# A change to a kernel

A Trainium2 kernel in raw Bass. Each change is traced through the code before it is run; then its result is given, and at the end why.

## The inputs

From the reference program:

~~~python
D_MODEL = 1024
BATCH = 1
SEQ = 256
DEPTH = 2
D_FF = 2816
EPS = 1e-6
NSA_HEADS = 8
NSA_KV_GROUPS = 2
HEAD_DIM = 64
NSA_WIDTH = NSA_HEADS * HEAD_DIM
KV_WIDTH = NSA_KV_GROUPS * HEAD_DIM
CMP_BLOCK = 32
CMP_STRIDE = 16
CMP_HIDDEN = 128
SLC_BLOCK = 64
RATIO = SLC_BLOCK // CMP_STRIDE
SLC_TOP_N = 16
WINDOW = 512
Q_BLOCK = 128
FORCE_BONUS = 1e4
CONV_WIDTH = 512
CONV_K = 3
IN_SIZES = (NSA_WIDTH, 3 * NSA_HEADS, KV_WIDTH, KV_WIDTH, KV_WIDTH, KV_WIDTH,
            KV_WIDTH, KV_WIDTH, CONV_WIDTH, CONV_WIDTH, CONV_WIDTH)
IN_COLS = sum(IN_SIZES)
IN_SPLITS = tuple(int(s) for s in np.cumsum(IN_SIZES)[:-1])
MIX_OUT = NSA_WIDTH + CONV_WIDTH
RWKV_HEAD = 64
RWKV_HEADS = D_MODEL // RWKV_HEAD
DECAY_LORA = 64
AAA_LORA = 64
GATE_LORA = 128
LNX_EPS = 64e-5
DEPTH_2 = 1
MEM_LEN = 256
SSD_HEADS = 16
SSD_HEAD_DIM = 64
SSD_INNER = SSD_HEADS * SSD_HEAD_DIM
SSD_GROUPS = 4
SSD_STATE = 128
SSD_CONV = 4
SSD_CHUNK = 128
ATT_HEADS = 16
ATT_HEAD_DIM = 64
KV_RANK = 256
def setup_inputs(seed=0):
    out = dict(first_inputs(seed))
    for name, value in second_inputs(seed + 1).items():
        if name != "x":
            out[name + "_2"] = value
    for name, value in third_inputs(seed + 2).items():
        if name != "x":
            out[name + "_3"] = value
    return out
def setup_inputs(seed=0):
    import zlib
    import numpy as np
    out = dict(_drawn_inputs(seed))
    spreads = {}
    factors = {'gla_b_gate_3': 3.42, 'gla_norm_3': 35.028, 'kv_norm_3': 23.006, 'swa_sinks_3': 64.0}
    for name, (base, spread) in spreads.items():
        noise = np.random.default_rng([zlib.crc32(name.encode()), seed]).standard_normal(out[name].shape)
        drawn = base * np.exp(spread * noise) if base else spread * noise
        out[name] = __import__('jax').numpy.asarray(drawn.astype(out[name].dtype))
    for name, factor in factors.items():
        out[name] = (out[name] * factor).astype(out[name].dtype)
    return out
~~~

## The kernel

This version passes the check below. Parts that the changes do not touch are left out, as marked.

~~~python
import itertools
from contextlib import ExitStack
import numpy as np
import concourse.bass as bass
from concourse import mybir
P = 128
D = 1024
FF = 2816
NF = FF // P
T1 = 256
T3 = 272
NPAR = 2
# ... lines 13 to 81 left out
    cos, sin, turn = np.ones((P, T3), np.float32), np.zeros((P, T3), np.float32), np.zeros((P, P), np.float32)
# ... lines 83 to 94 left out
def bc(ap, *shape):
    full = list(ap.shape) + list(shape)
    for _ in shape:
        ap = ap.unsqueeze(len(ap.shape))
    return ap.broadcast_to(full)
# ... lines 100 to 107 left out
class Line:
    def __init__(self, e, own):
        self.e, self.own, self.n, self.top = e, own, 0, {}
    def wait_ge(self, h, v):
        if self.top.get(id(h), 0) < v:
            self.top[id(h)] = v
            self.e.wait_ge(h, v)
    def mark(self, inst):
        inst.then_inc(self.own, 1)
        self.n += 1
    def turn(self):
        self.wait_ge(self.own, self.n)
    def tt(self, o, a, b, op):
        return self.e.tensor_tensor(o, a, b, op)
# ... lines 122 to 125 left out
    def stt(self, o, a, s, b, op0, op1):
        return self.e.scalar_tensor_tensor(o, a, s, b, op0, op1)
# ... lines 128 to 135 left out
    def mm3(self, o, a, b, first=True, final=True, loose=False):
        self.mm(o, a[0], b[0], first, False, loose)
        self.mm(o, a[0], b[1], False, False, loose)
        return self.mm(o, a[1], b[0], False, final, loose)
# ... lines 140 to 143 left out
class Weights:
    def __init__(self, K):
        self.K, self.units = K, []
# ... lines 147 to 152 left out
        self.his, self.before, self.last = [], [], {}
    def add(self, *aps, spare=None, at=()):
        first, at = len(self.units), list(at)
        for i, ap in enumerate(aps):
            w, key = first + i, self.nring % NHI
            if i in at:
                key = id(spare), at.index(i) % len(spare)
                self.his.append(spare[key[1]])
            else:
                self.his.append(self.hi_[:, key * UNIT:(key + 1) * UNIT])
                self.nring += 1
            self.before.append(self.last.get(key))
            self.last[key] = w
            self.units.append(ap)
        return first
    def views(self, w):
        r = w % NRAW * UNIT
        return self.his[w], self.lo_[:, r:r + UNIT]
    def col(self, w, k):
        return [x[:, k * P:(k + 1) * P] for x in self.views(w)]
    def load(self, sp, start, end=None):
        for w in range(start, len(self.units) if end is None else end):
            if w >= NRAW:
                sp.wait_ge(self.done, w - NRAW + 1)
            r = w % NRAW * UNIT
            sp.e.dma_start(self.raw[:, r:r + UNIT], self.units[w]).then_inc(self.landed[w % NRAW], 16)
    def hi(self, act, upto):
        for w in range(self.at_act, min(upto, len(self.units))):
# ... lines 181 to 184 left out
            act.act(self.views(w)[0], self.raw[:, r:r + UNIT], ACT.Copy).then_inc(self.cvh, 1)
# ... lines 186 to 189 left out
        hi, lo = self.views(w)
        return e.tt(lo, self.raw[:, r:r + UNIT], hi.bitcast(F32), ALU.subtract)
    def lo(self, dve, upto):
        for w in range(self.at_dve, min(upto, len(self.units))):
            if w % 3 != 2:
                self.low(dve, w).then_inc(self.cvl, 1)
            self.at_dve = w + 1
# ... lines 197 to 201 left out
    def need(self, pe, w):
        if w % 3 == 2:
            pe.wait_ge(self.cvp, w // 3 + 1)
        else:
            pe.wait_ge(self.cvl, w - w // 3 + 1)
    def used(self, w):
        return self.done, w + 1
class K:
    def __init__(self, nc, ctx, d, out):
# ... lines 211 to 214 left out
        self.W = Weights(self)
# ... lines 216 to 232 left out
        self.banks = ctx.enter_context(nc.psum_tensor("ps", [P, 8, 512], F32))
        self.ps = [self.banks[:, i, :] for i in range(8)]
# ... lines 235 to 284 left out
        self.K = K
# ... lines 286 to 289 left out
        K, W = self.K, self.K.W
# ... lines 291 to 307 left out
        K, late = self.K, self.asked
# ... lines 309 to 325 left out
        self.K, self.prev, self.ol = K, prev, K.sem("out")
# ... lines 327 to 341 left out
class Norm:
    def __init__(self, K, T, mult, add, bank, sq=None):
        self.K, self.T, self.mult, self.add, self.bank = K, T, mult, add, bank
        self.sq = K.sq if sq is None else sq
        self.sum, self.var, self.rs, self.spr = [K.sig(n, 1) for n in ("nsum", "nvar", "nrs", "nspr")]
# ... lines 347 to 349 left out
    def sums(self, pe, parts, first=True, final=True):
        K, ps = self.K, self.K.ps[self.bank]
        last = len(parts) - 1
        for i, (k, ready) in enumerate(parts):
            pe.wait_ge(*ready)
# ... lines 355 to 359 left out
    def variance(self, dve, over=None, then=None):
        ps = self.K.ps[self.bank]
# ... lines 362 to 369 left out
        t.then_inc(self.var.h, 1)
# ... lines 371 to 373 left out
    def power(self, pool):
        half = self.K.c("half")
        pool.wait_ge(*self.var(0))
# ... lines 377 to 380 left out
        K = self.K
# ... lines 382 to 385 left out
class RmsExit:
    BANK = 6
    def __init__(self, K, T, down, gain, j, half, over=None, sq=None):
        self.K, self.T, self.down, self.over = K, T, down, over
# ... lines 390 to 394 left out
        down.early = self.early
    def early(self, pe, n):
# ... lines 397 to 405 left out
        K, T = self.K, self.T
# ... lines 407 to 412 left out
        K, T = self.K, self.T
# ... lines 414 to 431 left out
        K, T = self.K, self.T
# ... lines 433 to 439 left out
class LayerExit:
    def __init__(self, K, T, down, n, half):
        self.K, self.T, self.down, self.n = K, T, down, n
# ... lines 443 to 449 left out
        K, T = self.K, self.T
# ... lines 451 to 462 left out
        K, T = self.K, self.T
# ... lines 464 to 467 left out
    def dve(self, dve):
        K, T = self.K, self.T
# ... lines 470 to 477 left out
        for k in range(8):
            y = K.yT[:, k, 0:T]
            dve.stt(y, self.mean[:, 0:T], -1.0 / D, y, ALU.mult, ALU.add).then_inc(self.yc.h, 1)
# ... lines 481 to 490 left out
    def upd_act(self, act, k):
        K, T = self.K, self.T
        act.wait_ge(*self.yn(k))
        act.act(K.xT[:, k, 0:T], K.yT[:, k, 0:T], ACT.Identity,
                bias=K.col(f"ln{self.n}_b_2", k)).then_inc(self.xa.h, 1)
    def upd_dve(self, dve, k):
        K, T = self.K, self.T
        dve.wait_ge(*self.norm.spr(0))
        y = K.yT[:, k, 0:T]
        dve.stt(y, y, K.col(f"ln{self.n}_g_2", k), self.norm.out, ALU.mult, ALU.mult).then_inc(self.yn.h, 1)
# ... lines 501 to 503 left out
    def __init__(self, K, T, prev, gain, j, kept=True, led=False, bank=4):
        self.K, self.T, self.prev, self.led = K, T, prev, led
# ... lines 506 to 512 left out
        self.var, self.after = K.small[:, 0:3], 4e-6
    def act(self, act):
        K, T = self.K, self.T
# ... lines 516 to 536 left out
        K, T = self.K, self.T
# ... lines 538 to 552 left out
        K, T = self.K, self.T
# ... lines 554 to 556 left out
        K, T = self.K, self.T
# ... lines 558 to 570 left out
        self.K, self.T, self.prev, self.lead = K, T, lead, lead
# ... lines 572 to 590 left out
        self.K, self.T, self.prev = K, T, prev
        self.hh, self.hl = K.sig("hh", 8), K.sig("hl", 8)
    def act(self, act):
        K, T = self.K, self.T
# ... lines 595 to 601 left out
        K, T = self.K, self.T
# ... lines 603 to 612 left out
class Full:
    def __init__(self, K, T, prev, gain, j=0, parts=True):
        self.K, self.T, self.prev, self.parts = K, T, prev, parts
# ... lines 616 to 624 left out
        K, T = self.K, self.T
# ... lines 626 to 632 left out
    def dve(self, dve):
        K, T = self.K, self.T
# ... lines 635 to 638 left out
        for k in range(9):
            if k < 8:
                dve.wait_ge(*self.prev.x(k))
                dve.stt(K.sq[:, k, 0:T], K.xT[:, k, 0:T], self.gain(k), self.norm.out,
# ... lines 643 to 650 left out
class Down:
    BANKS = (6, 7, 0, 1, 2, 3, 4, 5)
    def __init__(self, K, T, name, src, nk, ready, free=None, spare=()):
        self.K, self.T, self.src, self.nk, self.ready, self.free = K, T, src, nk, ready, free
        self.u = K.W.add(*[K.d[name][j] for j in range(nk)], spare=spare, at=range(nk - len(spare), nk))
        self.after = self.u + nk
        self.ahead = 6 + len(spare)
# ... lines 658 to 685 stand in the diff
    def act(self, act):
        for k in range(self.nk - 3):
            self.K.W.hi(act, min(self.u + k + self.ahead, self.upto(3)))
    def dve(self, dve):
        for k in range(self.nk - 3):
            self.K.W.lo(dve, min(self.u + k + self.ahead, self.upto(3)))
    def pool(self, pool):
        for k in range(self.nk - 3):
            self.K.W.lo_pool(pool, min(self.u + k + self.ahead, self.upto(3)))
class Ffn:
    def __init__(self, K, T, wg, wu, wd, entry, exit_):
        self.K, self.T, self.entry = K, T, entry
# ... lines 698 to 703 left out
        self.down = Down(K, T, wd, K.hf, NF, self.hfl, lambda n: self.mul(NF - 4 + n // 2), K.spare)
# ... lines 705 to 709 left out
    def unit(self, pe, u, ps):
        K, T = self.K, self.T
        K.W.need(pe, u)
        for k in range(8):
            t = pe.mm3(ps[:, 0:T], K.W.col(u, k), [x[:, k, 0:T] for x in K.HL], k == 0, k == 7)
        t.then_inc(K.W.done, 1)
    def pe(self, pe):
        K, T = self.K, self.T
# ... lines 718 to 749 left out
        K, T, W, u = self.K, self.T, self.K.W, self.u
# ... lines 751 to 774 left out
        K, T, W, u = self.K, self.T, self.K.W, self.u
# ... lines 776 to 799 left out
        K, W, u = self.K, self.K.W, self.u
# ... lines 801 to 821 left out
class Param:
    def __init__(self, K, slot, *loads):
        self.K, self.slot, self.loads = K, slot, loads
        self.name = f"par{slot}"
        K.count[self.name] = K.count.get(self.name, 0) + 16 * len(loads)
        self.v = K.count[self.name]
    def view(self, i=0):
        off, w, p0, p1, _ = self.loads[i]
        return self.K.par[p0:p1, self.slot * SLOT + off:self.slot * SLOT + off + w]
    def load(self, pool):
        for i, (_, _, _, _, src) in enumerate(self.loads):
            pool.e.dma_start(self.view(i), src).then_inc(self.K.sem(self.name), 16)
    def have(self):
        return self.K.sem(self.name), self.v
class Mixer:
    def lin(self, pe, u, ps, src, T, ready=None):
        W = self.K.W
        W.need(pe, u)
        for k in range(8):
            if ready:
                pe.wait_ge(*ready(k))
            t = pe.mm3(ps[:, 0:T], W.col(u, k), [x[:, k, 0:T] for x in src], k == 0, k == 7)
        t.then_inc(W.done, 1)
    def first(self, pe, u, banks, src, T, ready):
        W = self.K.W
        for k in range(8):
            pe.wait_ge(*ready(k))
# ... lines 849 to 853 left out
class Nsa(Mixer):
    def __init__(self, K, entry, exit_):
        K.begin()
        self.K, self.entry = K, entry
# ... lines 858 to 862 left out
        self.kp = [buf(2 * T1, 2, T1) for _ in range(2)]
# ... lines 864 to 871 left out
        self.S = buf(16 * T1, 8, 2, T1)
# ... lines 873 to 883 left out
        self.gt, self.gs = K.own("gate", 1), K.own("gsig", 1)
        self.cE, self.c1, self.c1g, self.c2, self.ckv = [K.own(n, 2) for n in ("cE", "c1", "c1g", "c2", "ckv")]
        self.cvt, self.chh, self.chl = [K.own(n, 4) for n in ("cvt", "chh", "chl")]
        self.sc, self.mx, self.ex, self.pr, self.tr, self.pta, self.pv, self.oh, self.ol = [
            K.sig(n, 8) for n in ("scores", "rowmax", "exps", "probs", "turned", "pta", "pv", "oh", "ol")]
        self.down = Down(K, T1, "nsa_out", self.mix, 8, lambda k: self.ol(4 + k) if k < 4 else self.chl(k - 4), spare=spare)
# ... lines 890 to 895 left out
    def pe(self, pe):
        K, W, ps, ev = self.K, self.K.W, self.K.ps, self.ev
        src = K.HL
# ... lines 899 to 905 left out
        t.then_inc(self.gt.h, 1)
# ... lines 907 to 946 left out
        K = self.K
# ... lines 948 to 955 left out
    def scores(self, pe, w):
        K, m, u = self.K, w // 4, w % 4
        nk = P * (m + 1)
# ... lines 959 to 970 left out
        t.then_inc(self.sc.h, 1)
    def few(self, pe):
        K = self.K
# ... lines 974 to 992 left out
    def turn(self, pe, w):
        K, m, u = self.K, w // 4, w % 4
        pe.wait_ge(*self.pr(w))
        if w:
            pe.wait_ge(*self.pta(w - 1))
        else:
            pe.wait_ge(*self.fc(3))
        for r in range(2):
            h, b = 2 * u + r, K.ps[5 + r]
            for x in range(2):
                for c in range(m + 1):
                    at = (x * (m + 1) + c) * P
                    t = pe.tr(b[:, at:at + P], self.S[:, h, x, c * P:(c + 1) * P], K.ident)
        t.then_inc(self.tr.h, 1)
    def values(self, pe, w):
        K, m, u = self.K, w // 4, w % 4
# ... lines 1009 to 1023 left out
    def act(self, act):
        K, W, ps, ev = self.K, self.K.W, self.K.ps, self.ev
        self.entry.act(act)
        for j in range(22):
# ... lines 1028 to 1039 left out
            if j == 1:
                act.wait_ge(*self.gt(0))
# ... lines 1042 to 1076 left out
    def exps(self, act, w):
        m, u = w // 4, w % 4
        nk = P * (m + 1)
# ... lines 1080 to 1095 left out
    def dve(self, dve):
        K, W, ps, ev = self.K, self.K.W, self.K.ps, self.ev
# ... lines 1098 to 1100 left out
        dve.wait_ge(*self.gt(0))
# ... lines 1102 to 1143 left out
        K = self.K
# ... lines 1145 to 1152 left out
        K = self.K
# ... lines 1154 to 1162 left out
        K, z, t = self.K, self.z, self.K.tmp[:, c, 0:T1]
# ... lines 1164 to 1180 left out
    def few_max(self, dve):
        K = self.K
# ... lines 1183 to 1194 left out
        dve.tt(s, s, bc(self.mx3, 15), ALU.subtract).then_inc(self.fx.h, 1)
    def few_probs(self, dve):
# ... lines 1197 to 1207 left out
        dve.tt(s, s, bc(den, 15), ALU.mult).then_inc(self.fp.h, 1)
    def rowmax(self, dve, w):
        K, m, u = self.K, w // 4, w % 4
        nk = P * (m + 1)
        mx, _ = self.st[u]
        m22 = mx.rearrange("p (h x) -> p h x", h=2)
        dve.wait_ge(*self.sc(w))
# ... lines 1215 to 1225 left out
    def probs(self, dve, w):
        m, u = w // 4, w % 4
        nk = P * (m + 1)
# ... lines 1229 to 1241 left out
    def pool(self, pool):
        W = self.K.W
# ... lines 1244 to 1248 left out
        for j in range(22):
            W.lo_pool(pool, self.u + j + 6)
            if j == 2:
                pool.wait_ge(*self.gt(0))
# ... lines 1253 to 1256 left out
class Rwkv(Mixer):
    C0 = float(np.exp(np.float64(-0.5)))
    EVERY, HOPS, NB, NS = 5, 23, 8, 5
    def __init__(self, K, entry, exit_):
        K.begin()
        self.K, self.entry = K, entry
# ... lines 1263 to 1266 left out
        self.pk = Param(K, 0, row("l1_k_k", 0), row("l1_k_a", 1024))
        self.pn = Param(K, 0, row("l1_lnx_g", 0), row("l1_lnx_b", 1024))
# ... lines 1269 to 1271 left out
        self.r, self.k, self.v, self.a, self.lw, self.kk = [v3(2048 * i) for i in range(6)]
        W = 12288
        self.xm = [K.HL, [K.over(f"xm{i}", W + 2048 * i, 8, T1) for i in range(2)], K.HL]
        self.sc = v3(W + 4096)
        flat = lambda v: v.rearrange("p k t -> p (k t)")
        self.xf = [flat(v).rearrange("p (k t) -> p k t", k=8) for v in (self.lw, self.a, self.kk)]
# ... lines 1278 to 1283 left out
        self.T = [s[:, 1536:2048].rearrange("p (i x c) -> p i x c", i=2, x=4) for s in slots]
# ... lines 1285 to 1291 left out
        self.ss = s[:, 0:32].rearrange("p (m h) -> p m h", m=2)
# ... lines 1293 to 1295 left out
        self.var = [s[:, 96 + 8 * i:100 + 8 * i] for i in range(2)]
        sg = K.own
        self.xx, self.xt, self.hh, self.hl, self.xl = [
            sg(*a) for a in (("xx", 8), ("xmt", 24), ("xmh", 24), ("xml", 24), ("xlora", 3))]
        self.l1, self.lt, self.one, self.l2, self.sg = [sg(*a) for a in (
            ("lora1", 3), ("lorat", 3), ("one", 1), ("lora2", 8), ("sigm", 8))]
        self.pd, self.ed, self.ea = [sg(*a) for a in (("proj", 9), ("evd", 6), ("eva", 6))]
        self.kq, self.ks, self.kn, self.kr, self.kd, self.kp = [sg(*a) for a in (
            ("kk", 2), ("kksq", 2), ("kkn", 1), ("kkr", 1), ("keys", 2), ("keysp", 1))]
        self.xb, self.bo = sg("extra", 2), sg("bonus", 2)
        n = self.NB
        names = ("p0", "ex", "vd", "vp", "t0", "ara", "bkd", "s0", "m4", "l0", "tm", "tt", "gt", "ge", "mv", "y0",
                 "ysq", "yvar", "ypow", "y1", "y2")
        (self.p0, self.xe, self.vd, self.vp, self.t0, self.ara, self.bkd, self.s0, self.m4, self.l0, self.tm, self.tt,
         self.gt, self.ge, self.mv, self.y0, self.yq, self.yv, self.yw, self.y1, self.y2) = [sg("kb_" + x, n) for x in names]
        self.lw_, self.wd, self.lp, self.td = [[sg("kb_" + x + str(ln), 20) for ln in range(2)]
                                               for x in ("lw", "wd", "lp", "td")]
        self.ze, self.uu, self.ue, self.ps_ = [sg("kb_" + x, 2 * n) for x in ("ze", "u", "ue", "ps")]
        self.z_, self.st_ = sg("kb_z", 12), sg("kb_st", 12)
        self.tb, self.th, self.tl = [sg("kb_" + x, 4) for x in ("tb", "th", "tl")]
        spare = [K.alias(f"rws{i}", K.Aat + 4 * (2048 + UNIT * i), UNIT)[:, :] for i in range(3)]
        self.down = Down(K, T1, "l1_w_o", K.HL, 8, lambda q: self.tl(q // 2), spare=spare)
# ... lines 1318 to 1322 left out
    def reg(self, buf, i):
        m, _, cs = self.at(i)
        return buf[:, m, cs]
    def heads4(self, buf, i):
        return self.reg(buf, i).rearrange("p (u r j) -> p r u j", u=2, r=2)
    def compact(self, buf, i):
        return self.reg(buf, i).rearrange("p (x j) -> p x j", x=4)
    def lv(self, sig, i, lv):
        return sig[i % 2](i // 2 * 5 + lv)
    def z(self, i, c):
        return self.mv(i) if i < 4 and c == 0 else self.z_(i if i < 4 else 2 * i + c - 4)
# ... lines 1334 to 1345 left out
    def project(self, pe, n, banks, more=None):
        K, W = self.K, self.K.W
        x = self.xm[n]
        for q in range(8):
            w = self.u + 8 * n + q
            W.need(pe, w)
            pe.wait_ge(*self.hl(8 * n + q))
            hi, lo = W.views(w)
            for m in range(2):
                for h in range(2):
                    t = pe.mm3(K.ps[banks + 2 * m + h][:, :], [y[:, q, m * P:(m + 1) * P] for y in x],
# ... lines 1357 to 1364 left out
    def pe(self, pe):
        K, ps = self.K, self.K.ps
# ... lines 1367 to 1370 left out
        lora = p3(self.p1.view(), 8)
# ... lines 1372 to 1375 left out
                t = pe.mm(ps[j][0:w, 0:T1], lora[:, q, c0:c0 + w], self.xf[j][:, q, :], q == 0, q == 7)
            t.then_inc(self.l1.h, 1)
        pe.wait_ge(*self.ed(3))
# ... lines 1379 to 1385 stand in the diff
    def second(self, pe, e):
        j, m, h = 1 - e // 4, e // 2 % 2, e % 2
        wa = self.p2.view()
# ... lines 1389 to 1400 left out
    def pe_hop(self, pe, i, s):
        K, ps = self.K, self.K.ps
        m, hg, cs = self.at(i)
        sl, ln = i % self.NS, i % 2
        l, v = self.reg(self.lw, i), self.heads4(self.v, i)
        if s == 0:
            if i:
                pe.wait_ge(*self.tm(i - 1))
                pe.wait_ge(*self.ge(i - 1))
# ... lines 1410 to 1438 left out
        elif s == 3:
# ... lines 1440 to 1447 left out
            pe.mm(ps[1][:, 0:256], self.lT[:, 2, m * P:(m + 1) * P], self.pg.view(0)[:, cs]).then_inc(self.gt.h, 1)
# ... lines 1449 to 1471 left out
        elif s < 20:
# ... lines 1473 to 1475 left out
            U = self.compact(self.kk, i)
            if n == 0:
                if m or c:
                    pe.wait_ge(*self.mv(i))
# ... lines 1480 to 1488 left out
            elif n == 1:
# ... lines 1490 to 1496 left out
            else:
# ... lines 1498 to 1500 left out
                for u in range(2):
                    for r in range(2):
# ... lines 1503 to 1505 left out
                            pe.mm(out, A4[q, r, u, :], U[q, x, :], False, False, True)
                            pe.mm(out, K4[q, r, u, :], v[q, r, u, :], False, True, True)
# ... lines 1508 to 1514 stand in the diff
                for mm in range(2):
                    at = (2 * q + mm) * P
                    t = pe.tr(b[:, at:at + P], self.r[:, mm, (2 * hg + q) * P:(2 * hg + q + 1) * P], K.ident)
            t.then_inc(self.tb.h, 1)
    def values(self, pe, i):
# ... lines 1520 to 1525 left out
        if i > 1:
            pe.wait_ge(*self.y0(i - 2))
            if i > 5:
                pe.wait_ge(*self.tl(i - 6))
# ... lines 1530 to 1537 left out
        t.then_inc(self.mv.h, 1)
    def upto(self, n):
        return self.u + 5 + (3 * n // 5 if n < 16 else n - 6 if n < 19 else 13 + (n - 19) // 2)
    def act(self, act):
        W = self.K.W
# ... lines 1543 to 1558 left out
        for e in range(8):
# ... lines 1560 to 1564 left out
            if e < 2:
                act.wait_ge(*self.kq(e))
                act.act(self.sc[:, e, :], self.kk[:, e, :], ACT.Square).then_inc(self.ks.h, 1)
            if e == 3:
                act.wait_ge(*self.kn(0))
                act.act(self.ss, self.ss, ACT.Sqrt).then_inc(self.kr.h, 1)
# ... lines 1571 to 1585 left out
    def act_hop(self, act, i, s):
        K, ps, C0 = self.K, self.K.ps, self.C0
        ln, sl = i % 2, i % self.NS
# ... lines 1589 to 1603 left out
        elif s == 3:
            act.wait_ge(*self.gt(i))
            act.act(self.reg(self.lw, i), ps[1][:, 0:256], ACT.Copy).then_inc(self.ge.h, 1)
        elif s in (14, 17):
# ... lines 1608 to 1615 left out
        elif s in (15, 18):
# ... lines 1617 to 1621 left out
        elif s == 20:
            act.wait_ge(*self.y0(i))
            act.act(self.sqs[ln], self.reg(self.r, i), ACT.Square).then_inc(self.yq.h, 1)
# ... lines 1625 to 1629 left out
    def dve(self, dve):
        K, W, T = self.K, self.K.W, T1
# ... lines 1632 to 1647 left out
        for j in range(3):
            for q in range(8):
                t = dve.stt(self.xf[j][:, q, :], xx[:, q, 0:T], K.col("l1_mu", (1, 4, 5)[j] * 8 + q), h[:, q, 0:T],
# ... lines 1651 to 1656 left out
            if q == 3:
                self.evac_dve(dve, 1, self.r)
        self.mix_lo(dve, 23)
# ... lines 1660 to 1666 stand in the diff
        W.lo(dve, self.next + 5)
    def mix_part(self, dve, n):
        K, q = self.K, n % 8
        dve.stt(K.tmp[:, q % 4, 0:T1], K.yT[:, q, 0:T1], K.col("l1_mu", (2, 0, 3)[n // 8] * 8 + q), K.sq[:, q, 0:T1],
# ... lines 1671 to 1674 left out
        K, q = self.K, n % 8
        hi, lo = self.xm[n // 8]
# ... lines 1677 to 1684 left out
    def keys(self, dve):
        W = self.K.W
        h3 = lambda ap: ap.rearrange("p (h j) -> p h j", j=64)
        kkg, kag = self.pk.view(0), self.pk.view(1)
        k, a, kk, sc, ss = self.k, self.a, self.kk, self.sc, self.ss
        dve.wait_ge(*self.ea(1))
        dve.wait_ge(*self.ed(1))
        dve.wait_ge(*self.l1(2))
        dve.wait_ge(*self.pk.have())
        for m in range(2):
            dve.tt(kk[:, m, :], k[:, m, :], kkg, ALU.mult).then_inc(self.kq.h, 1)
        for m in range(2):
            W.lo(dve, self.u + 22 + m)
            dve.wait_ge(*self.ks(m))
            dve.mark(dve.red(ss[:, m, :], h3(sc[:, m, :]), ALU.add))
        dve.turn()
# ... lines 1701 to 1722 stand in the diff
        ln, sl = i % 2, i % self.NS
        T, M4 = self.T[sl], self.M4[sl]
        if s == 0:
            ex = self.ex[ln]
            dve.wait_ge(*self.xe(i))
            dve.wait_ge(*self.kd(m))
            if m:
                dve.wait_ge(*self.kp(0))
# ... lines 1731 to 1734 left out
            for x, (y, e) in enumerate(((self.kk, 0), (self.r, 1), (self.a, 2), (self.k, 2))):
                t = dve.tt(self.vec[ln][:, x, :], self.reg(y, i), ex[:, e, :], ALU.mult)
# ... lines 1737 to 1742 left out
        elif s == 1:
            dve.wait_ge(*self.t0(i))
            dve.cp(self.BK[ln].rearrange("p i u t -> p (i u t)"), ps[1][:, :]).then_inc(self.bkd.h, 1)
        elif s == 2:
# ... lines 1747 to 1751 left out
        elif s == 3:
# ... lines 1753 to 1756 left out
        elif s < 14:
            lv, half = (s - 4) // 2, (s - 4) % 2
            b = self.Lb(i)
            if half == 0:
                dve.wait_ge(*self.lv(self.lw_, i, lv))
                dve.tt(self.compact(self.kk, i), b[:, 0:256].rearrange("p (x c) -> p x c", x=4),
                       bc_mid(K.c("level", lv, 64), 4), ALU.mult).then_inc(self.wd[ln].h, 1)
            else:
# ... lines 1765 to 1767 left out
                dve.tt(T[:, f:2], T[:, f:2], b[:, 256 * f:512].rearrange("p (i x c) -> p i x c", i=2 - f, x=4),
                       ALU.subtract).then_inc(self.td[ln].h, 1)
        elif s in (16, 19):
            c = (s - 16) // 3
            dve.wait_ge(*self.ps_(2 * i + c))
            if m == 0 or c == 0:
                for u in range(2):
                    p = self.Sb(i, 1)[:, 256 + 128 * c + 64 * u:320 + 128 * c + 64 * u]
                    st = self.ST[:, hg, u, :]
                    if m or c:
                        dve.wait_ge(*(self.st(i, 0) if c else self.st(i - 4, 1)))
                        t = dve.stt(st, st, self.pc[sl][:, u, c:c + 1], p, ALU.mult, ALU.add)
                    else:
                        if i == 0:
                            dve.wait_ge(*self.bo(1))
                        t = dve.cp(st, p)
# ... lines 1784 to 1790 stand in the diff
            dve.turn()
            dve.ts(var, var, 1.0 / 64, 64e-5, ALU.mult, ALU.add).then_inc(self.yv.h, 1)
# ... lines 1793 to 1799 stand in the diff
                   K.H[:, 2 * hg:2 * hg + 2, 0:T1].bitcast(F32), ALU.subtract).then_inc(self.tl.h, 1)
    def centre(self, dve, i):
        mu = self.mu[i % 2]
        y = self.reg(self.r, i).rearrange("p (u r j) -> p u r j", u=2, r=2)
# ... lines 1804 to 1809 left out
        for r in range(2):
            t = dve.tt(y[:, :, r, :], p[r], bc(mu[:, :, r], 64), ALU.subtract)
        t.then_inc(self.y0.h, 1)
    def pool(self, pool):
        W = self.K.W
# ... lines 1815 to 1817 left out
        self.p1.load(pool)
        self.p2.load(pool)
        self.entry.pool(pool)
        W.lo_pool(pool, self.u + 18)
        pool.wait_ge(*self.l1(2))
        self.pk.load(pool)
# ... lines 1824 to 1831 stand in the diff
        self.down.pool(pool)
        self.exit.pool(pool)
        W.lo_pool(pool, self.next + 5)
    def pool_hop(self, pool, i, s):
        K = self.K
        m, hg, cs = self.at(i)
        ln, sl = i % 2, i % self.NS
        h3 = lambda ap: ap.rearrange("p (h j) -> p h j", j=64)
        if s == 0:
            if i == 0:
                pool.wait_ge(*K.W.used(self.u + 23))
                pool.wait_ge(*self.ed(3))
                pool.wait_ge(*self.ea(3))
                pool.mark(pool.tt(self.ext[0], self.r[:, 0, :], self.k[:, 0, :], ALU.mult))
                pool.turn()
            pool.wait_ge(*self.vd(i))
            if m:
                pool.wait_ge(*self.kp(0))
            for y in (self.a, self.k):
                t = pool.tt(self.reg(y, i), self.reg(y, i), self.ex[ln][:, 3, :], ALU.mult)
            t.then_inc(self.vp.h, 1)
            if i == 1:
                pool.mark(pool.tt(self.ext[1], self.r[:, 1, :], self.k[:, 1, :], ALU.mult))
            if i < 2:
# ... lines 1856 to 1861 stand in the diff
            pool.mark(pool.tt(Tt, self.M4[sl][:, :, 0, 0:64], bc_mid(K.c("nup"), 4), ALU.mult))
            pool.turn()
            pool.tt(Tt, Tt, bc_mid(K.c("id64"), 4), ALU.add).then_inc(self.tt.h, 1)
        elif s == 20:
            vb = self.reg(self.v, i)
            pool.wait_ge(*self.ps_(2 * i + 1))
            pool.wait_ge(*self.bo(1))
            pool.mark(pool.tt(h3(vb), h3(vb), bc(self.bonus[:, m, 4 * hg:4 * hg + 4], 64), ALU.mult))
            pool.turn()
            pool.wait_ge(*self.pn.have())
# ... lines 1872 to 1879 stand in the diff
            pool.turn()
            pool.mark(pool.tt(y, y, self.reg(self.v, i), ALU.add))
            pool.turn()
            pool.wait_ge(*self.ge(i))
            pool.tt(y, y, self.reg(self.lw, i), ALU.mult).then_inc(self.y2.h, 1)
class Hybrid(Mixer):
    def __init__(self, K, entry, exit_):
        K.begin()
        K.hybrid = self
        self.K, self.entry = K, entry
        d, sg = K.d, K.own
# ... lines 1891 to 1907 left out
        self.S = K.A[:, a3 + 4096:a3 + 6144].rearrange("p (w r t) -> p w r t", w=4, r=2)
# ... lines 1909 to 1911 left out
        self.sel, self.sc = at(a7, 512, a=2), at(a7 + 512, 512, a=2)
# ... lines 1913 to 1929 left out
        self.g0, self.gm, self.gl, self.ge, self.cse, self.csp, self.gld, self.g1, self.gy = [
            sg("hy_" + n, c) for n, c in (("g0", 8), ("gm", 8), ("gl", 8), ("ge", 8), ("cse", 4), ("csp", 4), ("gld", 8),
                                          ("g1", 8), ("gy", 8))]
        self.yz, self.yq, self.ysum, self.yv, self.yw, self.ysp, self.yn, self.yh, self.yl = [
            sg("hy_" + n, c) for n, c in (("yz", 8), ("yq", 8), ("ysum", 1), ("yvar", 1), ("ypow", 1), ("yspr", 2),
                                          ("yn", 8), ("yh", 8), ("yl", 8))]
        self.cq, self.cs, self.cr, self.cw, self.cn, self.ch, self.cl = [sg("hy_" + n, c) for n, c in (
            ("csq", 1), ("csum", 1), ("crec", 1), ("csqrt", 1), ("cn", 2), ("ch", 2), ("cl", 2))]
        self.dssd = Down(K, T1, "w_proj_ssd_2", self.yp, 8, self.yl,
                         free=lambda n: self.yn(3) if n == 5 else self.yn(7) if n == 6 else self.ev(41))
# ... lines 1940 to 1952 left out
        self.down = Down(K, T1, "w_out_2", self.mp, 8, self.ml, free=self.mm, spare=spare)
# ... lines 1954 to 2067 left out
    def group(self, pe, n):
        m, gr = n // 4, n % 4
        tc = slice(m * P, (m + 1) * P)
        G, L, _ = self.gbanks(n)
# ... lines 2072 to 2099 left out
    def y_sums(self, pe):
        K = self.K
        for j in range(8):
            pe.wait_ge(*self.yq(j))
# ... lines 2104 to 2108 left out
    def y_spread(self, pe):
        K = self.K
        pe.wait_ge(*self.yw(0))
# ... lines 2112 to 2116 left out
    def c_sums(self, pe):
# ... lines 2118 to 2121 left out
        t.then_inc(self.cs.h, 1)
# ... lines 2123 to 2165 left out
    def scores(self, pe, w):
        K, m, u = self.K, w // 8, w % 8
        nk = P * (m + 1)
# ... lines 2169 to 2176 left out
    def turn(self, pe, w):
        K, m, u = self.K, w // 8, w % 8
        pe.wait_ge(*self.pr(w))
        if w > 1:
            pe.wait_ge(*self.pta(w - 2))
        else:
            pe.wait_ge(*self.uve(w))
        for r in range(2):
            for c in range(m + 1):
                at = (r * (m + 1) + c) * P
                t = pe.tr(K.ps[4 + w % 2][:, at:at + P], self.S[:, w % 4, r, c * P:(c + 1) * P], K.ident)
        t.then_inc(self.tr.h, 1)
# ... lines 2189 to 2201 left out
    def act(self, act):
# ... lines 2203 to 2207 left out
        for j in range(43):
# ... lines 2209 to 2249 left out
            if 18 < j < 27:
# ... lines 2251 to 2255 left out
                act.act(self.GL[:, n % 2], self.GL[:, n % 2], ACT.Exp).then_inc(self.ge.h, 1)
            if 29 < j < 34:
                for q in (2 * (j - 30), 2 * (j - 30) + 1):
                    act.wait_ge(*self.yz(q))
                    act.act(K.sq[:, q, 0:T1], self.yss[:, q, :], ACT.Square).then_inc(self.yq.h, 1)
# ... lines 2261 to 2327 left out
    def exps(self, act, w):
        nk = P * (w // 8 + 1)
# ... lines 2330 to 2335 left out
    def dve(self, dve):
# ... lines 2337 to 2341 left out
        for j in range(43):
# ... lines 2343 to 2371 left out
            if 19 < j < 28:
                n = j - 20
                dve.wait_ge(*self.ge(n))
# ... lines 2375 to 2392 left out
            if j == 34:
                dve.wait_ge(*self.ysum(0))
                dve.ts(self.nr, ps[2][:, 0:8], 1.0 / 256, 1e-6, ALU.mult, ALU.add).then_inc(self.yv.h, 1)
            if j == 36:
                r = K.rstd[:, 0, 0:T1]
                dve.wait_ge(*self.cs(0))
# ... lines 2399 to 2401 left out
            if j == 37:
                dve.wait_ge(*self.cw(0))
                for q in range(2):
                    dve.wait_ge(*ev(32 + q))
                    c = self.cT[:, q, :]
                    dve.stt(c, c, K.col("kv_norm_w_2", q), K.rstd[:, 0, 0:T1], ALU.mult, ALU.mult).then_inc(self.cn.h, 1)
# ... lines 2408 to 2481 left out
    def decays(self, dve):
        dve.wait_ge(*self.t0(0))
        dve.wait_ge(*self.sp1(0))
        dve.stt(self.dt, self.dt, 0.0, self.scr, ALU.max, ALU.add).then_inc(self.sp2.h, 1)
# ... lines 2486 to 2490 left out
    def conv(self, dve, j):
# ... lines 2492 to 2500 left out
        dve.stt(v, u[:, 0:T1], wc[0], v, ALU.mult, ALU.add).then_inc(self.cv.h, 1)
    def decay(self, dve, n):
        K, m, gr = self.K, n // 4, n % 4
        G, L, _ = self.gbanks(n)
# ... lines 2505 to 2513 left out
    def weigh(self, dve, h):
        dve.wait_ge(*self.ir(h))
        for m in range(2):
            nk = P * (m + 1)
# ... lines 2518 to 2525 left out
    def pick(self, dve):
# ... lines 2527 to 2530 left out
        for m in range(2):
            nk = P * (m + 1)
# ... lines 2533 to 2553 left out
    def rowmax(self, dve, w):
        K, m, u = self.K, w // 8, w % 8
        nk = P * (m + 1)
# ... lines 2557 to 2570 left out
    def probs(self, dve, w):
        nk = P * (w // 8 + 1)
# ... lines 2573 to 2580 left out
    def pool(self, pool):
# ... lines 2582 to 2588 left out
        for j in range(42):
            W.lo_pool(pool, self.u + j + 6)
            if 22 < j < 27:
# ... lines 2592 to 2594 left out
                cs = self.CS[:, gr % 2]
                pool.tt(cs, cs, bc_mid(self.BC[:, 4 + gr, P:T1], 4), ALU.mult).then_inc(self.csp.h, 1)
            if j == 34:
                pool.wait_ge(*self.yv(0))
                pool.tt(self.nr, self.nr, K.c("half").broadcast_to([P, 8]), ALU.pow).then_inc(self.yw.h, 1)
# ... lines 2600 to 2610 left out
class Mem(Mixer):
# ... lines 2612 to 2675 left out
    def scores(self, pe, w):
# ... lines 2677 to 2683 left out
        t.then_inc(self.sc.h, 1)
    def turn(self, pe, w):
        pe.wait_ge(*self.pr(w))
        if w > 1:
            pe.wait_ge(*self.pta(w - 2))
        for c in range(2):
            t = pe.tr(self.K.ps[w % 2][:, c * P:(c + 1) * P], self.S[:, w, c * P:(c + 1) * P], self.K.ident)
        t.then_inc(self.tr.h, 1)
# ... lines 2692 to 2781 left out
    def rowmax(self, dve, w):
        mx, _ = self.st[w]
        dve.wait_ge(*self.sc(w))
# ... lines 2785 to 2807 left out
class Enter3:
# ... lines 2809 to 2814 left out
    def load(self, pool):
        if not self.asked:
            self.pm.load(pool)
        self.asked = True
# ... lines 2819 to 2822 left out
    def dve(self, dve):
        K = self.K
        dve.wait_ge(*self.pm.have())
        dve.cp(K.xT[:, :, T1:T3], p3(self.pm.view(), 8)).then_inc(self.mc.h, 1)
# ... lines 2827 to 2842 left out
class Gla(Mixer):
# ... lines 2844 to 3110 left out
    def rest(self, dve):
# ... lines 3112 to 3116 left out
        dve.tt(self.gk[:, :, T1:T3], bc(en[:, :, T3 - 1], 16), en[:, :, T1:T3], ALU.subtract).then_inc(self.d4.h, 1)
# ... lines 3118 to 3182 left out
class Rope:
# ... lines 3184 to 3186 left out
    def pe(self, pe, j, src, bank):
        pe.wait_ge(*self.qs(j))
        pe.mm(bank[:, 0:T3], self.K.c("turn"), src).then_inc(self.rm.h, 1)
    def pool(self, pool, j, src, t1, cos):
        pool.wait_ge(*self.qs(j))
        pool.tt(t1, src, cos, ALU.mult).then_inc(self.t1.h, 1)
# ... lines 3193 to 3197 left out
class Shared(Mixer):
# ... lines 3199 to 3214 left out
    def pe(self, pe):
        K, W, T = self.K, self.K.W, T3
        for k in range(8):
# ... lines 3218 to 3223 left out
            if k < 7:
                t.then_inc(self.kd.h, 1)
# ... lines 3226 to 3299 left out
class Swa(Mixer):
# ... lines 3301 to 3400 left out
    def scores(self, pe, w):
# ... lines 3402 to 3413 left out
        t.then_inc(self.sc.h, 1)
    def turn(self, pe, w):
        b = self.K.ps[4]
        pe.wait_ge(*self.pr(w))
        if w:
            pe.wait_ge(*self.pta(w - 1))
        else:
            pe.wait_ge(*self.tb(0))
        for r in range(2):
            pe.tr(b[:, r * P:(r + 1) * P], self.row(w)[:, 176 * r:176 * r + P], self.K.ident)
        t = pe.tr(b[0:48, 256:384], self.row(w)[:, P:176], self.K.ident)
        t.then_inc(self.tr.h, 1)
# ... lines 3426 to 3547 left out
    def rowmax(self, dve, w):
# ... lines 3549 to 3551 left out
        dve.wait_ge(*self.sc(w))
# ... lines 3553 to 3562 left out
    def probs(self, dve, w):
# ... lines 3564 to 3568 left out
        dve.tt(s, s, bc(den, 144), ALU.mult).then_inc(self.pr.h, 1)
    def meta_max(self, dve):
# ... lines 3571 to 3581 left out
        dve.tt(self.S2[0:16], self.S2[0:16], bc(mx, 16), ALU.subtract).then_inc(self.m2.h, 1)
    def meta_probs(self, dve):
# ... lines 3584 to 3592 left out
        dve.tt(s, s, bc(den, 16), ALU.mult).then_inc(self.m4.h, 1)
# ... lines 3594 to 3794 left out
~~~

## The check

Each version is built for the chip and then run in the instruction-level simulator with its race detector on. The run must end, and the outputs must be finite and agree with the reference within bounds. A version can fail by a data race, a semaphore race, a deadlock, NaN or inf, wrong values, a read of memory that it has not written, or a refusal by the build. The simulator fills memory that was never written with NaN and refuses most reads of bytes that still belong to an earlier tile.

## Change 1, to the kernel above

~~~diff
--- before.py
+++ after.py
@@ -658,28 +658,40 @@
         self.reach = self.after + (5 if spare else 2)
         self.fin = K.sig("down", 7)
         self.early = None
+        self.order, self.did = range(8), set()
     def upto(self, n):
         return min(self.after + n, self.reach)
     def ps(self, n):
         return self.K.ps[self.BANKS[n]]
     def bank(self, n):
         return self.fin(n) if n < 7 else self.K.W.used(self.u + self.nk - 1)
+    def products(self, pe, k, n):
+        K, T = self.K, self.T
+        K.W.need(pe, self.u + k)
+        pe.wait_ge(*self.ready(k))
+        w = [x[:, n * P:(n + 1) * P] for x in K.W.views(self.u + k)]
+        return pe.mm3(self.ps(n)[:, 0:T], w, [x[:, k, 0:T] for x in self.src], k == 0, k == self.nk - 1)
+    def ahead_of(self, pe, k, banks):
+        for n in banks:
+            self.products(pe, k, n)
+            self.did.add((k, n))
     def pe(self, pe):
         K, T, nk = self.K, self.T, self.nk
         ends = nk > 8
         groups = [range(3)] * ends + [(k,) for k in range(3 * ends, nk - 3)] + [range(nk - 3, nk)]
         for ks in groups:
-            for n in range(8):
+            end = ks[-1] == nk - 1
+            order = range(8) if end else self.order
+            for n in order:
                 if self.free and ks[0] == 0:
                     pe.wait_ge(*self.free(n))
-                if self.early and ks[-1] == nk - 1:
+                if self.early and end:
                     self.early(pe, n)
                 for k in ks:
-                    K.W.need(pe, self.u + k)
-                    pe.wait_ge(*self.ready(k))
-                    w = [x[:, n * P:(n + 1) * P] for x in K.W.views(self.u + k)]
-                    t = pe.mm3(self.ps(n)[:, 0:T], w, [x[:, k, 0:T] for x in self.src], k == 0, k == nk - 1)
-                    if n == 7:
+                    if (k, n) in self.did:
+                        continue
+                    t = self.products(pe, k, n)
+                    if n == order[-1]:
                         t.then_inc(K.W.done, 1)
                     elif k == nk - 1:
                         t.then_inc(self.fin.h, 1)
@@ -1379,7 +1391,12 @@
         pe.wait_ge(*self.ea(3))
         pe.wait_ge(*self.p2.have())
         self.project(pe, 2, 4, lambda q: self.second(pe, q))
+        self.down.order = (2, 3, 4, 5, 6, 7, 1, 0)
         self.ticks(lambda i, s: self.pe_hop(pe, i, s))
+        for n, free in ((6, self.tl(2)), (7, self.y0(6)), (1, self.y0(7))):
+            pe.wait_ge(*free)
+            for k in range(6):
+                self.down.ahead_of(pe, k, (n,))
         pe.wait_ge(*self.tl(3))
         self.down.pe(pe)
         self.exit.pe(pe)
@@ -1508,7 +1525,12 @@
                         t = pe.mm(self.Sb(i, r)[q, 128 + 64 * u:192 + 64 * u], self.M4[sl][q, x, 0, 64:128], U[q, x, :],
                                   False, True, True)
                 t.then_inc(self.ps_.h, 1)
-        elif s == 22 and m:
+        if i == 7 and s in (15, 18, 20, 21):
+            if s == 15:
+                pe.wait_ge(*self.ge(7))
+            for k in {15: (0, 1), 18: (2, 3), 20: (4,), 21: (5,)}[s]:
+                self.down.ahead_of(pe, k, range(2, 6))
+        if s == 22 and m:
             b = self.Sb(i, 0)
             pe.wait_ge(*self.y2(i))
             for q in range(2):
@@ -1660,7 +1682,6 @@
         W.lo(dve, self.u + 21)
         self.keys(dve)
         self.evac_dve(dve, 2, self.v)
-        W.lo(dve, self.u + 29)
         self.ticks(lambda i, s: self.dve_hop(dve, i, s))
         self.down.dve(dve)
         self.exit.dve(dve)
@@ -1701,22 +1722,28 @@
         dve.mark(dve.ts(ss, ss, 1e-12, None, ALU.max))
         dve.turn()
         dve.e.reciprocal(ss, ss).then_inc(self.kn.h, 1)
-        for m in range(2):
-            dve.wait_ge(*self.sg(2 * m + 1))
-            dve.mark(dve.stt(sc[:, m, :], a[:, m, :], -1.0, kag, ALU.add, ALU.mult))
-            W.lo(dve, self.u + 24 + m)
+        self.scaled(dve, 0)
+        self.moved(dve, 0)
+        dve.wait_ge(*self.kr(0))
+        dve.mark(dve.tt(h3(kk[:, 0, :]), h3(kk[:, 0, :]), bc(ss[:, 0, :], 64), ALU.mult))
+        dve.turn()
+        dve.tt(a[:, 0, :], a[:, 0, :], kk[:, 0, :], ALU.mult).then_inc(self.kd.h, 1)
+    def scaled(self, dve, m):
+        dve.wait_ge(*self.sg(2 * m + 1))
+        dve.mark(dve.stt(self.sc[:, m, :], self.a[:, m, :], -1.0, self.pk.view(1), ALU.add, ALU.mult))
+    def moved(self, dve, m):
+        k = self.k
+        dve.turn()
+        dve.mark(dve.stt(k[:, m, :], self.sc[:, m, :], 1.0, k[:, m, :], ALU.add, ALU.mult))
+    def second_keys(self, dve, s):
+        kk = self.kk[:, 1, :].rearrange("p (h j) -> p h j", j=64)
+        if s == 1:
+            self.scaled(dve, 1)
+        elif s == 2:
+            self.moved(dve, 1)
+        else:
             dve.turn()
-            dve.mark(dve.stt(k[:, m, :], sc[:, m, :], 1.0, k[:, m, :], ALU.add, ALU.mult))
-        dve.wait_ge(*self.kr(0))
-        for m in range(2):
-            dve.wait_ge(*self.kq(m))
-            t = dve.tt(h3(kk[:, m, :]), h3(kk[:, m, :]), bc(ss[:, m, :], 64), ALU.mult)
-            if m == 0:
-                dve.mark(t)
-                dve.turn()
-                t = dve.tt(a[:, m, :], a[:, m, :], kk[:, m, :], ALU.mult)
-            t.then_inc(self.kd.h, 1)
-            W.lo(dve, self.u + 26 + m)
+            dve.tt(kk, kk, bc(self.ss[:, 1, :], 64), ALU.mult).then_inc(self.kd.h, 1)
     def dve_hop(self, dve, i, s):
         K, ps = self.K, self.K.ps
         m, hg, cs = self.at(i)
@@ -1784,7 +1811,11 @@
                 t.then_inc(self.st_.h, 1)
             if s == 19:
                 self.centre(dve, i)
-        elif s == 20:
+        if i == 0 and s in (1, 2, 3):
+            self.second_keys(dve, s)
+        if 0 < i < 7 and s == 3:
+            K.W.lo(dve, self.u + 23 + i)
+        if s == 20:
             var = self.var[ln]
             dve.wait_ge(*self.yq(i))
             dve.mark(dve.red(var, self.sqs[ln].rearrange("p (h j) -> p h j", j=64), ALU.add))
@@ -1793,7 +1824,19 @@
         elif s == 21:
             y = self.reg(self.r, i).rearrange("p (h j) -> p h j", j=64)
             dve.wait_ge(*self.yw(i))
-            dve.tt(y, y, bc(self.var[ln], 64), ALU.mult).then_inc(self.y1.h, 1)
+            t = dve.tt(y, y, bc(self.var[ln], 64), ALU.mult)
+            if i < 7:
+                t.then_inc(self.y1.h, 1)
+                return
+            y = self.reg(self.r, i)
+            dve.mark(t)
+            dve.turn()
+            dve.mark(dve.tt(y, y, self.pn.view(0)[:, cs], ALU.mult))
+            dve.turn()
+            dve.mark(dve.tt(y, y, self.reg(self.v, i), ALU.add))
+            dve.turn()
+            dve.wait_ge(*self.ge(i))
+            dve.tt(y, y, self.reg(self.lw, i), ALU.mult).then_inc(self.y2.h, 1)
         elif s == 22 and m:
             dve.wait_ge(*self.th(hg))
             dve.tt(K.L[:, 2 * hg:2 * hg + 2, 0:T1], self.Sb(i, 0)[:, :].rearrange("p (q t) -> p q t", q=2),
@@ -1824,8 +1867,6 @@
         W.lo_pool(pool, self.u + 24)
         pool.wait_ge(*self.l2(7))
         self.pg.load(pool)
-        pool.wait_ge(*self.kd(1))
-        pool.tt(self.a[:, 1, :], self.a[:, 1, :], self.kk[:, 1, :], ALU.mult).then_inc(self.kp.h, 1)
         self.pn.load(pool)
         W.lo_pool(pool, self.u + 29)
         self.ticks(lambda i, s: self.pool_hop(pool, i, s))
@@ -1856,6 +1897,9 @@
                 pool.turn()
                 pool.wait_ge(*self.pg.have())
                 pool.tt(self.ext[i], self.ext[i], self.pg.view(1), ALU.mult).then_inc(self.xb.h, 1)
+            if i == 0:
+                pool.wait_ge(*self.kd(1))
+                pool.tt(self.a[:, 1, :], self.a[:, 1, :], self.kk[:, 1, :], ALU.mult).then_inc(self.kp.h, 1)
         elif s == 3:
             Tt = self.T[sl][:, 1]
             pool.wait_ge(*self.m4(i))
@@ -1872,8 +1916,10 @@
             pool.mark(pool.tt(vb, vb, self.pn.view(1)[:, cs], ALU.add))
             pool.wait_ge(*self.yv(i))
             var = self.var[ln]
+            if i == 7:
+                pool.turn()
             pool.tt(var, var, K.c("half").broadcast_to([P, 4]), ALU.pow).then_inc(self.yw.h, 1)
-        elif s == 21:
+        elif s == 21 and i < 7:
             y = self.reg(self.r, i)
             pool.wait_ge(*self.y1(i))
             pool.mark(pool.tt(y, y, self.pn.view(0)[:, cs], ALU.mult))
~~~

### Trace

1. Hunks in order.
 - Down: adds `order`, `did`, `products`, `ahead_of`; `pe` skips pairs in `did` and moves the `W.done` increment to `order[-1]`.
 - Rwkv.pe: sets `down.order = (2,3,4,5,6,7,1,0)`; after the ticks it runs k=0..5 early for n=6, 7, 1.
 - pe_hop: at i=7, s=15, 18, 20, 21, runs k=0..5 early for n=2..5; `elif s == 22` becomes `if`.
 - dve: removes `W.lo(dve, self.u + 29)`.
 - keys: keeps half m=0, and moves m=1 into `second_keys` at hop 0, s=1, 2, 3.
 - dve_hop: `second_keys`, `K.W.lo(dve, self.u + 23 + i)`, and for i=7 the final y chain with its `y2` increment.
 - pool: the `kp` product moves into hop 0; hop 7 gets a `turn` before `yw` and loses s=21.

2. Which banks do the early products write? `BANKS = (6, 7, 0, 1, 2, 3, 4, 5)`, so n=2..5 are banks 0..3, n=6 is 4, n=7 is 5, n=1 is 7 and n=0 is 6. With EVERY=5 and HOPS=23, hop 7 s=15 falls on tick 50, beside hop 6 s=20. Bank 1 was last written by the `gt` matmul at s=3 and drained by ACT's copy with `ge`; `pe.wait_ge(*self.ge(7))` closes bank 1. The last readers of banks 0, 2 and 3 go through `Lb` and hidden lines, so nothing is claimed for them. The level work ends at DVE s<14, and PE at s=14 onward uses its product.

3. Are the operands ready? `ready(k)` is `tl(k // 2)`. `tl(0)` comes from hop 4 s=22, tick 42; `tl(1)` from tick 47; `tl(2)` from tick 52. Reads are k=0,1 at tick 50, k=2,3 at tick 53, k=4 at tick 55, k=5 at tick 56. Each producer's tick precedes its reader's, and the wait is inside `products`.

4. Are the weights converted? With 24 projection units, `down.u` is u+24. DVE's `K.W.lo(dve, self.u + 23 + i)` for i=1..6 reaches the exclusive bound u+29 at tick 33, which covers k=0..4. Unit k=5 is u+29 itself, first needed at tick 56. Its low part comes from `down.dve` or `down.pool` after their ticks, or from hidden lines. If it fell to DVE, DVE's s=22 would wait on `th(3)`, which follows PE's own s=22 transposes: a cycle. `need` sends w%3==2 to Pool. With Nsa at 22+8 units and three Ffn before Rwkv at 66 each, u would be 228 and 257%3 is 2, so Pool would own it; Pool has no s=21 work for i=7 and does not wait on PE's s=22 in printed lines. The layer totals and ACT's hi conversion of that unit (its slot is a spare) are in hidden lines, so this place stays undecided.

5. Now the `W.done` count. Previously every unit k of a Down had its n=7 product signalled: `if n == 7: t.then_inc(K.W.done, 1)`, eight increments for nk=8. In the new code nk=8 gives `ends` False, so the groups are (0,), (1,), (2,), (3,), (4,) and range(5, 8).
 - `did` after the ticks and the loop after them holds (k, n) for k=0..5 and n=1..7.
 - Groups k=0..4 use `self.order`, whose last entry is 0. Only (k, 0) is not in `did`, so each runs once and increments `done`: five increments.
 - The end group has `end` True, so `order = range(8)` and `order[-1]` is 7. At n=0, k=5, 6, 7 run, without `done`. At n=1..6, k=5 is skipped and k=6, 7 run; k=7 gives `fin`. At n=7, k=5 meets `if (k, n) in self.did: continue`; k=6 and k=7 increment `done`.

6. Does something else signal unit k=5? `ahead_of` calls `products`, discards the returned instruction, and only does `self.did.add((k, n))`. `products` has no `then_inc`. Its (5, 7) call comes from `for k in range(6): self.down.ahead_of(pe, k, (n,))`, followed by no increment. So the Down adds 5 + 2 = 7 to `done`, where its eight units should give 8.

7. Who waits for the missing one? `bank(7)` is `self.K.W.used(self.u + self.nk - 1)`, which is `(done, u + nk)` for the eighth output block. After the last product `done` stands at most at u + nk - 1. The exit bodies are left out, but `bank` is the only printed signal for n=7, since `fin` is limited to n<7. The exit draining bank 5 would wait for a value PE has not raised. The next increment comes from the following layer's units, whose inputs wait through `ready`/entry signals on this exit's x: a cycle.

8. Could a later layer lift `done` past it? Each later unit adds exactly one and each wait counts absolute unit numbers, so the deficit stays for the rest of the program. `sp.wait_ge(self.done, w - NRAW + 1)` also runs one late, and the final Down's `bank(7)` would need a total that no increment reaches. So the shortage cannot heal.

9. `second_keys` and `kp`. DVE hop 0 s=1 writes sc m=1 with a mark, s=2 does `turn` then k m=1, s=3 does `turn`, scales kk and raises `kd` to 2. Pool's hop 0 waits `kd(1)` and raises `kp`. DVE's first wait on `kp` is for m=1, at hop 4, tick 20. DVE's printed s=1 waits on `t0(0)`, and Pool's `vp` is issued before the new wait. No cycle is visible there.

10. `y2` gets seven increments from Pool and the eighth from DVE. DVE's last chain waits `yw(7)`, which Pool issues after its hop 6 s=21 product in the strict FIFO the Trainium skill gives for GpSimd; its wrapper cores may overlap, but the added `pool.turn()` and own marks stand between. In hop 7 that `turn` also covers the `v` write before DVE reads v. Each DVE step on y but the last has a mark and a `turn` after it.

11. Weighing: bank reuse at tick 50 and the k=5 conversion rest partly on hidden lines. The lost `done` increment follows from printed code on every schedule and starves the wait for output block 7 after the Rwkv Down, and the last one in the program as well. The forecast is that the run stops with engines waiting on each other.

Verdict before the run: it deadlocks (chance of passing: 4 in 100).

### Result

The version failed with a data race.

~~~text
RaceCondition: Single-core race (core 0)
WRITE(par_52) without proper synchronization with prior op READ(par_52) which is DVE instruction #789, but this WRITE is only synchronized with DVE instructions through #785. The current op is SDMA packets on SWDGE queue 0 (qPoolDynamic) engines 0,1,2,3,4,5,6,7,8,9,10,11,12,13,14,15 (#12 on engine 0).
Prior Instruction I-8792 : DVE TensorScalarPtr wait:S[s_c1]>=4 out=[dt.float32@arena_67_set+16384:[[18432, 128], [1, 1024]]] in=[dt.float32@arena_67_set+6144:[[18432, 128], [1, 1024]], -1, dt.float32@par_52_set+1024:[[4096, 128], [1, 1024]]] op0=AluOpType.add reverse0=False op1=AluOpType.mult reverse1=False apply_transpose=False is_tensor_scalar_addr=False is_scalar_tensor_tensor=True is_tensor_tensor_scan=False negate_second_output=False  update:S[s_own_dve]++1
Current Instruction I-13793 :  PL DMACopy out=[dt.float32@par_52_set+1024:[[4096, 128], [1, 1024]]] in=[dt.float32@in_l1_lnx_b_set:[[0, 128], [1, 1024]]] queue=qPoolDynamic mode=Copy oob_is_err=True cce_op=AluOpType.bypass single_packet=False ant_dge_precooked=False  update:S[s_par0]+=16
~~~

## Trying a fix

The message sets a `pn` packet writing `par_52+1024` against DVE #789, which reads it as `l1_k_a`; the load is synchronized only through #785. Offsets 16384 and 6144 are `sc` and `a` at m=0: `scaled(dve, 0)`. Both Params use slot 0. The change removed Pool's `kd(1)` wait before `pn.load`; m=1 reads even later. The load must follow that wait, now in hop 0. The same loss exposes `ext[0]`, reading `k[:, 0, :]` without `kd(0)`.

Steps 5 to 8 hold: unit k=5 lacks its `done`. `y1` is declared with eight counts but gets seven; a later layer likely reuses its semaphore. Step 4's open point: ACT likely converts unit k=5 after its ticks, behind `tb(3)`, so PE must transpose first.

~~~diff
--- before.py
+++ after.py
@@ -692,5 +692,5 @@
                         continue
                     t = self.products(pe, k, n)
-                    if n == order[-1]:
+                    if n == [x for x in order if (k, x) not in self.did][-1]:
                         t.then_inc(K.W.done, 1)
                     elif k == nk - 1:
@@ -1394,4 +1394,5 @@
         self.down.order = (2, 3, 4, 5, 6, 7, 1, 0)
         self.ticks(lambda i, s: self.pe_hop(pe, i, s))
+        self.down.ahead_of(pe, 5, range(2, 6))
         for n, free in ((6, self.tl(2)), (7, self.y0(6)), (1, self.y0(7))):
             pe.wait_ge(*free)
@@ -1526,8 +1527,8 @@
                                   False, True, True)
                 t.then_inc(self.ps_.h, 1)
-        if i == 7 and s in (15, 18, 20, 21):
+        if i == 7 and s in (15, 18, 20):
             if s == 15:
                 pe.wait_ge(*self.ge(7))
-            for k in {15: (0, 1), 18: (2, 3), 20: (4,), 21: (5,)}[s]:
+            for k in {15: (0, 1), 18: (2, 3), 20: (4,)}[s]:
                 self.down.ahead_of(pe, k, range(2, 6))
         if s == 22 and m:
@@ -1825,11 +1826,9 @@
             y = self.reg(self.r, i).rearrange("p (h j) -> p h j", j=64)
             dve.wait_ge(*self.yw(i))
-            t = dve.tt(y, y, bc(self.var[ln], 64), ALU.mult)
+            dve.tt(y, y, bc(self.var[ln], 64), ALU.mult).then_inc(self.y1.h, 1)
             if i < 7:
-                t.then_inc(self.y1.h, 1)
                 return
             y = self.reg(self.r, i)
-            dve.mark(t)
-            dve.turn()
+            dve.wait_ge(*self.y1(i))
             dve.mark(dve.tt(y, y, self.pn.view(0)[:, cs], ALU.mult))
             dve.turn()
@@ -1868,5 +1867,4 @@
         pool.wait_ge(*self.l2(7))
         self.pg.load(pool)
-        self.pn.load(pool)
         W.lo_pool(pool, self.u + 29)
         self.ticks(lambda i, s: self.pool_hop(pool, i, s))
@@ -1884,4 +1882,5 @@
                 pool.wait_ge(*self.ed(3))
                 pool.wait_ge(*self.ea(3))
+                pool.wait_ge(*self.kd(0))
                 pool.mark(pool.tt(self.ext[0], self.r[:, 0, :], self.k[:, 0, :], ALU.mult))
                 pool.turn()
@@ -1901,4 +1900,5 @@
                 pool.wait_ge(*self.kd(1))
                 pool.tt(self.a[:, 1, :], self.a[:, 1, :], self.kk[:, 1, :], ALU.mult).then_inc(self.kp.h, 1)
+                self.pn.load(pool)
         elif s == 3:
             Tt = self.T[sl][:, 1]
~~~

`kd(1)` follows both reads of the old gains, so the load cannot overtake them, and Pool still waits `pn.have()` before use. `kd(0)` orders `ext[0]` behind the new k. Unit k=5 raises `done` on its (5, 0) product, making eight; `y1` reaches eight. The early k=5 products now follow the last transposes. Banks 0 to 3 at s=15 and the `sc` buffer's reuse in hop 0 rest on left-out lines and remain the main risk. Chance of passing: 62 in 100.

The patched version passed the check.

The run confirms that the patched version passes (it was not run on a chip). The order it adds cures the overwrite, but no hunk was tested alone. Moving the k=5 products of banks 0 to 3 out of hop 7, s=21, gives up that overlap on a guess about ACT's left-out lines. That the short `y1` would harm a later layer is likewise a guess. The reuse of banks 0 to 3 at s=15 and of the `sc` buffer in hop 0 still rests on left-out lines; the passing run shows only that the check found no fault there.

## Why change 1 failed

A load into a shared slot has to follow the last read of what the slot held. In the kernel before the change, Pool's `kd(1)` wait stood before `self.pn.load(pool)`, and DVE raised that count after its reads of `l1_k_a`; this protected them. The rule is the message's, and a chip can be harmed too: the Trainium skill, in its architecture overview, calls unsynchronized concurrent access to the same memory a real hazard.

The trace in hindsight. Step 9 stopped short. It took "Pool's hop 0 waits `kd(1)` and raises `kp`" and asked only about a cycle, not what the moved wait had guarded. Step 1 likewise recorded only that the product moved. The diff prints the next line, `self.pn.load(pool)`, as unchanged context, and both `Param(K, 0, ...)` lines are printed, so the conflict could be seen. Pool's hop 0 read of `self.k[:, 0, :]`, no longer behind `kd`, was missed as well, and step 10 counted `y2` but not `y1`, which fell to seven.

The recount in steps 5 and 6 holds: seven `done` increments for eight units. That this hangs is likely but was not shown by a run, because the race was reported first; the patched version signals unit k=5 on its (5, 0) product. Step 11's forecast and the verdict named a deadlock, and the run reported a race that the trace had not seen.

To carry over. When a wait moves along with the instruction beside it, check every later instruction on that queue that it also covered: a read against the write that it needs, and above all a DMA that reloads a shared slot such as two `Param` objects on slot 0, against the last read of the old contents.
